# A change to a kernel

A Trainium2 kernel in raw Bass for eight cores. Each change is traced through the code before it is run; then its result is given, and at the end why.

## The inputs

From the reference program:

~~~python
D_MODEL = 1024
BATCH = 1
SEQ = 1024
DEPTH = 1
MIX_WIDTH = D_MODEL
GLA_WIDTH = MIX_WIDTH // 2
GLA_HEADS = 4
GLA_DV = GLA_WIDTH // GLA_HEADS
GLA_DK = GLA_DV // 2
GLA_GATE_RANK = 16
GLA_GATE_NORMALIZER = 16.0
GLA_CHUNK = 64
SB_WIDTH = MIX_WIDTH - GLA_WIDTH
SB_HEAD_DIM = 64
SB_HEADS = SB_WIDTH // SB_HEAD_DIM
SB_BLOCK = 128
MEM_LEN = 256
MEM_HEADS = 4
MEM_HEAD_DIM = D_MODEL // MEM_HEADS
D_FF = -(-8 * D_MODEL // (3 * 256)) * 256
RMS_EPS = 1e-6
GLA_QK_W = GLA_HEADS * GLA_DK
GLA_V_W = GLA_HEADS * GLA_DV
IN_SIZES = (GLA_QK_W, GLA_QK_W, GLA_V_W, GLA_V_W, GLA_GATE_RANK, SB_WIDTH, SB_WIDTH, SB_WIDTH)
D_IN = sum(IN_SIZES)
kernel_name = "hybrid_gla_stickbreaking_memxattn_swiglu"
_drawn_inputs = setup_inputs
def setup_inputs(seed: int = 0) -> dict:
    key = jax.random.key(seed)
    ks = jax.random.split(key, 24)
    f32 = jnp.float32
    def w(k, shape, fan_in):
        return jax.random.normal(k, (DEPTH,) + shape, f32) * (fan_in ** -0.5)
    def gain(k, n):
        return 1.0 + 0.01 * jax.random.normal(k, (DEPTH, n), f32)
    return {
        "x": jax.random.normal(ks[0], (BATCH, SEQ, D_MODEL), f32),
        "mem": jax.random.normal(ks[1], (BATCH, MEM_LEN, D_MODEL), f32),
        "mix_norm_w": gain(ks[2], D_MODEL),
        "w_in": w(ks[3], (D_MODEL, D_IN), D_MODEL),
        "w_gk_up": w(ks[4], (GLA_GATE_RANK, GLA_QK_W), GLA_GATE_RANK),
        "b_gk": 0.1 * jax.random.normal(ks[5], (DEPTH, GLA_QK_W), f32),
        "gla_norm_w": gain(ks[6], GLA_DV),
        "sb_norm_w": gain(ks[7], SB_HEAD_DIM),
        "w_out": w(ks[8], (MIX_WIDTH, D_MODEL), MIX_WIDTH),
        "xattn_norm_w": gain(ks[9], D_MODEL),
        "mem_norm_w": gain(ks[10], D_MODEL),
        "w_mq": w(ks[11], (D_MODEL, D_MODEL), D_MODEL),
        "w_mkv": w(ks[12], (D_MODEL, 2 * D_MODEL), D_MODEL),
        "mq_norm_w": gain(ks[13], MEM_HEAD_DIM),
        "mk_norm_w": gain(ks[14], MEM_HEAD_DIM),
        "w_mo": w(ks[15], (D_MODEL, D_MODEL), D_MODEL),
        "ffn_norm_w": gain(ks[16], D_MODEL),
        "w_gate_up": w(ks[17], (D_MODEL, 2 * D_FF), D_MODEL),
        "w_down": w(ks[18], (D_FF, D_MODEL), D_FF),
    }
def setup_inputs(seed=0):
    import zlib
    import numpy as np
    out = dict(_drawn_inputs(seed))
    spreads = {}
    factors = {'mix_norm_w': 4.708,
     'b_gk': 3.433,
     'gla_norm_w': 8.0,
     'sb_norm_w': 8.0,
     'xattn_norm_w': 8.0,
     'mem_norm_w': 8.0,
     'mq_norm_w': 8.0,
     'mk_norm_w': 8.0,
     'ffn_norm_w': 8.0}
    for name, (base, spread) in spreads.items():
        noise = np.random.default_rng([zlib.crc32(name.encode()), seed]).standard_normal(out[name].shape)
        drawn = base * np.exp(spread * noise) if base else spread * noise
        out[name] = __import__('jax').numpy.asarray(drawn.astype(out[name].dtype))
    for name, factor in factors.items():
        out[name] = (out[name] * factor).astype(out[name].dtype)
    return out
~~~

## The kernel

This version passes the check below. Parts that the changes do not touch are left out, as marked.

~~~python
from contextlib import ExitStack
import concourse.bass as bass
from concourse import mybir
ACT = mybir.ActivationFunctionType
ALU = mybir.AluOpType
AX = mybir.AxisListType
F32 = mybir.dt.float32
F32R = mybir.dt.float32r
BF16 = mybir.dt.bfloat16
CORES = 8
P = 128
SEQ = 1024
D = 1024
KT = D // P
TT = SEQ // P
HALF = 512
# ... lines 17 to 19 left out
GH, GDK, GDV, RANK = 4, 64, 128, 16
SUB = 32
NSUB = P // SUB
GCLAMP = 38.0 * 16.0
MASKED = -1.0e30
SBH, SBD = 8, 64
UNITS = 2 * SBH
# ... lines 27 to 36 stand in the diff
    if _c >= 2:
        PANELS.append((f"dn{_c - 2}", 2))
PANELS += [(f"dn{NCH - 2}", 2), (f"dn{NCH - 1}", 2)]
def piece_table():
    first, n = {}, 0
    for name, count in PANELS:
        first[name] = n
        n += count
    return first, n
FIRST, PIECES = piece_table()
COUNT = dict(PANELS)
def piece_of(name, j):
# ... lines 49 to 65 stand in the diff
HI_AT = [36 + 4 * s for s in range(8)] + [128] + [84, 88] + [96 + 4 * s for s in range(4)]
RAW_SLOT = slots(9, [(a, r) for a, r, _ in EXT])
HI_SLOT = slots(8, [(a, h) for a, _, h in EXT])
def split_engines():
    hi, lo = [], []
    for name, count in PANELS:
        for j in range(count):
            hi.append("dve" if name == "mv0" or name in ("vs", "mq1", "mv1") and j >= 2 else "act")
            lo.append("dve")
    return hi, lo
HI_ON, LO_ON = split_engines()
# ... lines 77 to 91 stand in the diff
        GROUPS.append(("S", 1))
    if _g == 4:
        GROUPS += [("ga0", 5), ("ga1", 6)]
# ... lines 95 to 104 left out
    for name, bank in GROUPS:
        table[name] = (bank, had[bank])
        had[bank] += 1
    return table
BANK = bank_table()
# ... lines 110 to 116 stand in the diff
            n += 1
            count[p] = n
    return group, count
USED_GROUP, USED_COUNT = last_uses()
class Steps:
    def __init__(self, eng, sem):
        self.eng, self.sem, self.done = eng, sem, 0
    def mark(self, ins):
        ins.then_inc(self.sem, 1)
        self.done += 1
        return self.done
    def settle(self, upto=None):
        self.eng.wait_ge(self.sem, upto or self.done)
def build(nc, io):
    with ExitStack() as ctx:
        BASE = 16512
        def at(name, kb, shape, dt=F32):
            return nc.alloc_sbuf_tensor_at(name, shape, dt, offset=BASE + int(kb * 1024))
        def sem(name):
            return ctx.enter_context(nc.semaphore(name))
# ... lines 137 to 139 left out
        X = 68
        xhi = at("xhi", X, [P, KT, SEQ], F32R)
        xraw = at("xraw", X + 32, [P, KT, SEQ])
        xlo = at("xlo", X + 32, [P, KT, SEQ], F32R)
        XN = 132
        xn = [at(f"xn{s}", XN + 4 * s, [P, D]) for s in range(4)]
        xthi = [at(f"xthi{s}", XN + 8 + 4 * s, [P, D], F32R) for s in range(2)]
        xtlo = [at(f"xtlo{s}", XN + 4 * s, [P, D], F32R) for s in range(2)]
        ks = at("ks", XN, [P, 4, SEQ])
# ... lines 149 to 158 stand in the diff
        ylo = at("ylo", G + 8, [P, KT, 256], F32R)
        yhi = at("yhi", G + 16, [P, KT, 256], F32R)
        negm = at("negm", G + 8, [P, P])
        kx = at("kx", G + 16, [P, 2, NSUB, P])
# ... lines 163 to 165 left out
        mraw = at("mraw", G + 8, [P, KT, MEM])
        mlo = at("mlo", G + 8, [P, KT, MEM], F32R)
        mhi = at("mhi", G + 16, [P, KT, MEM], F32R)
# ... lines 169 to 178 stand in the diff
        qT = at("qT", V + 8, [P, KT, P])
        prob = at("prob", V + 12, [P, 4, MEM])
        qsTlo = at("qsTlo", 188, [P, 4, P], F32R)
        qsThi = at("qsThi", 195, [P, 4, P], F32R)
        qsThi_odd = at("qsThi_odd", 192, [P, 4, P], F32R)
        qsTlo_odd = at("qsTlo_odd", 197, [P, 4, P], F32R)
        gout = at("gout", 190, [P, 512])
# ... lines 186 to 192 stand in the diff
        probt = at("probt", XN, [P, 8, P])
        hT = {"b": [at(f"hTb_{n}", XN + 4 + 4 * i, [P, KT, P], F32R) for i, n in enumerate(("hi", "lo"))],
              "a": [at(f"hTa_{n}", X + 44 + 4 * i, [P, KT, P], F32R) for i, n in enumerate(("hi", "lo"))]}
# ... lines 196 to 208 left out
        C = 204.125
        ident = at("ident", C, [P, P])
        ones = at("ones", C + 0.5, [P, P])
# ... lines 212 to 214 left out
        wcols = at("wcols", C + 2, [P, WC_N])
        small = at("small", C + 2.1875, [P, 192])
        ssq, lnv, rstd, rstd8 = small[:, 0:10], small[:, 10:20], small[:, 20:30], small[:, 30:31]
# ... lines 218 to 225 left out
        def bank(name):
            return ps_all[:, BANK[name][0], :]
        bank_full = [sem(f"bank_full{b}") for b in range(8)]
        bank_free = [sem(f"bank_free{b}") for b in range(8)]
        raw_landed = [sem(f"raw_landed{s}") for s in range(len(RAW_AT))]
        hi_made = {e: sem(f"hi_made_{e}") for e in ("act", "dve")}
        lo_made = {e: sem(f"lo_made_{e}") for e in ("dve",)}
# ... lines 233 to 246 stand in the diff
        mem_hi, mem_lo, kcomb_ready, kr_ready, kn_ready = (sem(n) for n in ("mem_hi", "mem_lo", "kcomb_ready", "kr_ready", "kn_ready"))
        sb_brk, sb_att, sb_av = sem("sb_brk"), sem("sb_att"), sem("sb_av")
        o_sq, o_ss, o_r = (sem(n) for n in ("o_sq", "o_ss", "o_r"))
        hT_hi, hT_lo = sem("hT_hi"), sem("hT_lo")
        x2_sq, x2_ss, r2_ready = sem("x2_sq"), sem("x2_ss"), sem("r2_ready")
        q_sq, rq_arg, rq_ln, rq_ready, nb_ready, p_ready = (sem(n) for n in ("q_sq", "rq_arg", "rq_ln", "rq_ready", "nb_ready", "p_ready"))
        x3_sq, x3_ss, r3_ready = sem("x3_sq"), sem("x3_ss"), sem("r3_ready")
        f_gate, f_hi, out_ready = sem("f_gate"), sem("f_hi"), sem("out_ready")
        act_step, dve_step, pool_step = sem("act_step"), sem("dve_step"), sem("pool_step")
        def wait_full(eng, name):
            b, n = BANK[name]
            eng.wait_ge(bank_full[b], n + 1)
        def wait_evacuated(eng, name):
            b, n = BANK[name]
            eng.wait_ge(bank_free[b], n + 1)
        def wait_bank(eng, name):
            b, n = BANK[name]
            if n:
                eng.wait_ge(bank_free[b], n)
        def full(name):
            return bank_full[BANK[name][0]]
        def freed(name):
            return bank_free[BANK[name][0]]
# ... lines 270 to 294 left out
        def _(sp):
            def piece(p):
                s, before = RAW_SLOT[p]
# ... lines 298 to 300 left out
            def pieces(a, b):
                for p in range(a, b):
                    piece(p)
            def tile(n, src):
                if n >= 4:
                    sp.wait_ge(xn_squared, n - 3)
                sp.dma_start(xn[n % 4][:], src).then_inc(xn_landed[n % 4], 16)
            def earlier_tile(t):
                if t < 2:
                    sp.wait_ge(xn_squared, TT + 1 + t)
                else:
                    sp.wait_ge(xn_used, t - 1)
                sp.dma_start(xn[t % 2][:], io["x_n"][t + 1]).then_inc(xn_landed[t % 2], 16)
# ... lines 314 to 330 stand in the diff
            for t in range(2):
                earlier_tile(t)
            pieces(FIRST["ks"], FIRST["ks"] + 4)
# ... lines 334 to 336 left out
            wait_full(sp, "go1")
            sp.dma_start(mraw[:], io["mem_t"]).then_inc(mem_landed, 16)
# ... lines 339 to 371 left out
        def _(pe):
# ... lines 373 to 383 left out
            def token_group(name, group, dst, s_hi, s_lo, per=2, wait_k=None, last_use=True, ks_=range(KT)):
                for k in ks_:
                    p, m_hi, m_lo = panel_k(name, k, per)
                    if k == 0:
                        wait_bank(pe, group)
                    if k % per == 0:
                        split_ready(p)
                    if wait_k is not None:
                        wait_k(k)
                    ins = three(dst, s_hi(k), s_lo(k), m_hi, m_lo, k == 0, k == KT - 1)
                    if k == KT - 1:
                        ins.then_inc(full(group), 1)
                    elif last_use and k % per == per - 1:
                        ins.then_inc(w_used, 1)
            def transposes(group, srcs, wait=True):
                if wait:
                    wait_bank(pe, group)
                for j, src in enumerate(srcs):
                    n = src.shape[0]
                    ins = pe.transpose(bank(group)[0:src.shape[1], j * P:j * P + n], src, ident[0:n, 0:n])
                ins.then_inc(full(group), 1)
# ... lines 405 to 471 stand in the diff
                for k in ks_:
                    p, s_hi, s_lo = panel_k("ks", k, 2)
                    if k == 0:
                        wait_bank(pe, f"ks{g}")
                    if g == 0 and k % 2 == 0:
                        split_ready(p)
                    c, fc = slice(hf * HALF, (hf + 1) * HALF), slice(f * P, (f + 1) * P)
# ... lines 479 to 481 left out
                    if k == KT - 1:
                        ins.then_inc(full(f"ks{g}"), 1)
            for t in range(TT - 1):
                if t in (2, 4):
                    key_group(0, range(0, 5) if t == 2 else range(5, KT))
                if t in (4, 6):
# ... lines 488 to 494 stand in the diff
                        wait_bank(pe, y)
                    ins = three(bank(y)[:, (k % 2) * 256:(k % 2 + 1) * 256], xthi[t % 2][:, kc], xtlo[t % 2][:, kc], ktokhi[:, t, :],
                                ktoklo[:, t, :], t == 0 and k % 2 == 0, t == TT - 2)
                    if t == TT - 2 and k % 2:
                        ins.then_inc(full(y), 1)
# ... lines 500 to 503 left out
            for k in range(KT):
# ... lines 505 to 508 left out
                for pr in range(2):
                    c, fc = slice(pr * 256, (pr + 1) * 256), slice(pr * P, (pr + 1) * P)
# ... lines 511 to 515 left out
            def gla_scores(a, b):
                for n in range(a, b):
                    r, pr, sub = n // (2 * NSUB), n // NSUB % 2, n % NSUB
# ... lines 519 to 550 left out
            def scores(u):
                h, hf = u // 2, u % 2
                r, pr = h % 2, h // 2
# ... lines 554 to 668 left out
            def down(c):
                pe.wait_ge(f_hi, c + 1)
                wait_evacuated(pe, f"hT{c}")
                last = c == NCH - 1
# ... lines 673 to 697 left out
        def _(act):
            st = Steps(act, act_step)
            def high(name, first=0, count=None):
                for j in range(first, COUNT[name] if count is None else first + count):
                    p = piece_of(name, j)
                    if HI_ON[p] == "act":
                        landed(act, p)
                        may_write_hi(act, p)
                        act.activation(w_hi_of(p)[:], raw[RAW_SLOT[p][0]][:], ACT.Identity).then_inc(hi_made["act"], 1)
            def squares(a, b):
                for t in range(a, b):
                    act.wait_ge(xn_landed[t % 4], 16 * (t // 4 + 1))
                    act.activation(xn[t % 4][:], xn[t % 4][:], ACT.Square, accum_out=ssq[:, t:t + 1]).then_inc(xn_squared, 1)
            def inverse_root(dst, ln, src, scale, ready):
                st.mark(act.activation(ln, src, ACT.Ln, bias=EPS, scale=scale))
                st.settle()
                act.activation(dst, ln, ACT.Exp, scale=-0.5).then_inc(ready, 1)
            act.preload_act_table_set("natural_log_exp_and_others")
            act.wait_ge(wcols_landed, 16)
            for k in range(KT):
# ... lines 718 to 794 stand in the diff
            for t in range(2, TT - 1):
                earlier_high(t)
            for b in range(4):
                wait_evacuated(act, f"y{b}")
                act.activation(yhi[:, 2 * b:2 * b + 2, :], yraw[:, 2 * b:2 * b + 2, :], ACT.Identity).then_inc(y_hi, 1)
            act.wait_ge(gx_ready, 1)
            act.activation(kx[:], kx[:], ACT.Exp, scale=1.0 / 16)
            act.activation(qx[:], qx[:], ACT.Exp, scale=1.0 / 16).then_inc(ge_ready, 1)
# ... lines 803 to 841 left out
            def turned_high(which, n):
                buf, g, c = "a" if which in ("mix", "ov") else "b", turned_group(which, n), slice(4 * n, 4 * n + 4)
                if buf == "a":
                    wait_full(act, g)
                    col = (WC_GLA, WC_SB)[n]
                    scale = wcols[:, col:col + 1] if which == "mix" else 1.0
# ... lines 848 to 917 left out
            for n in range(2):
                act.wait_ge(nb_ready, n + 1)
                for h in range(2 * n, 2 * n + 2):
                    ins = act.activation(prob[:, h, :], bank(f"sc{n}")[:, (h % 2) * MEM:(h % 2 + 1) * MEM], ACT.Exp, bias=nb[:, h:h + 1],
                                         scale=rq[:, h:h + 1], accum_out=den[:, h:h + 1])
# ... lines 923 to 953 left out
            def gate(c):
# ... lines 955 to 974 left out
        def _(dve):
            st = Steps(dve, dve_step)
            def low(name, first=0, count=None):
                for j in range(first, COUNT[name] if count is None else first + count):
                    p = piece_of(name, j)
                    if HI_ON[p] == "dve":
                        landed(dve, p)
                        may_write_hi(dve, p)
                        dve.tensor_copy(w_hi_of(p)[:], raw[RAW_SLOT[p][0]][:]).then_inc(hi_made["dve"], 1)
                    if LO_ON[p] == "dve":
                        dve.wait_ge(hi_made[HI_ON[p]], HI_COUNT[p])
                        dve.tensor_tensor(w_lo_of(p)[:], raw[RAW_SLOT[p][0]][:], w_hi_of(p)[:].bitcast(F32),
# ... lines 987 to 1050 stand in the diff
            for t in range(2, TT - 1):
                earlier_low(t)
            def key_tile(g):
                f, c = g // 2, slice((g % 2) * HALF, (g % 2 + 1) * HALF)
                wait_full(dve, f"ks{g}")
                dve.tensor_tensor(ks[:, f, c], bank(f"ks{g}"), rb[:, c], ALU.mult).then_inc(freed(f"ks{g}"), 1)
# ... lines 1057 to 1083 left out
            st.mark(dve.tensor_tensor(qx[:, 1], csum[:, :, P:P + 1].to_broadcast([P, 2, P]), cex, ALU.subtract))
            st.mark(dve.memset(qx[:, 2], 0.0))
            st.settle()
# ... lines 1087 to 1093 stand in the diff
            low("mk0", 0, 2)
            for r in range(2):
                wait_full(dve, f"ga{r}")
                dve.tensor_tensor(at_sb[:, r], bank(f"ga{r}")[:, 0:2 * P].rearrange("p (a i) -> p a i", a=2),
                                  gmask[:].unsqueeze(1).to_broadcast([P, 2, P]), ALU.mult).then_inc(freed(f"ga{r}"), 1)
# ... lines 1099 to 1101 left out
            for h in (0, 2, 1, 3):
                g = gout[:, h * GDV:(h + 1) * GDV]
                ins = dve.scalar_tensor_tensor(out=g, in0=bank(f"go{h % 2}")[:, h // 2 * GDV:(h // 2 + 1) * GDV], scalar=grs[:, h:h + 1],
# ... lines 1105 to 1136 left out
            for u in range(UNITS + 3):
                if u < UNITS:
# ... lines 1139 to 1141 left out
                    before = run[:, a:a + 1] if u % 2 else 1.0
                    scanned[u] = st.mark(dve.tensor_tensor_scan(out=run[:, a + 1:a + HALF + 1], data0=brk[u % 2][:], data1=brk[u % 2][:],
                                                                initial=before, op0=ALU.mult, op1=ALU.bypass))
# ... lines 1145 to 1163 left out
            def turned_low(which, n):
# ... lines 1165 to 1168 left out
                if buf == "a":
# ... lines 1170 to 1172 left out
                    if which == "mix":
                        col = (WC_GLA, WC_SB)[n]
                        ins = dve.scalar_tensor_tensor(out=dst, in0=src, scalar=wcols[:, col:col + 1], in1=high_part, op0=ALU.mult,
                                                       op1=ALU.subtract)
                    else:
                        ins = dve.tensor_tensor(dst, src, high_part, ALU.subtract)
# ... lines 1179 to 1279 left out
def lay_out(inputs):
# ... lines 1281 to 1301 left out
    order = sorted((piece_of(name, j), name, j) for name, count in PANELS for j in range(count))
    weights = np.stack([made[name][j] for _, name, j in order])
    kg = np.concatenate([w_in[:, COL_KG:COL_KG + 256], w_in[:, COL_GK:COL_GK + RANK]], axis=1)
    w_kg = np.ascontiguousarray(kg.reshape(KT, P, 272).transpose(1, 0, 2))
    up = rows(inputs["w_gk_up"])
    gains = [rows(inputs[n]).reshape(-1, P) for n in ("mix_norm_w", "xattn_norm_w", "mem_norm_w", "ffn_norm_w", "gla_norm_w")]
    sb = rows(inputs["sb_norm_w"])
    gains.append(np.concatenate([sb, sb]).reshape(1, P))
    gains += [rows(inputs[n]).reshape(-1, P) for n in ("mq_norm_w", "mk_norm_w", "b_gk")]
# ... lines 1311 to 1317 stand in the diff
    back = rows(inputs["x"])[::-1]
    maps = []
# ... lines 1320 to 1325 left out
def kernel(**inputs):
# ... lines 1327 to 1331 left out
    io = {name: nc.dram_tensor(name, a.shape, F32, kind="ExternalInput").ap() for name, a in maps[0].items()}
    io["out"] = nc.dram_tensor("out", (P, D), F32, kind="ExternalOutput").ap()
# ... lines 1334 to 1337 left out
~~~

## The check

Each version is built for the chip and then run in the instruction-level simulator with its race detector on. The run must end, and the outputs must be finite and agree with the reference within bounds. A version can fail by a data race, a semaphore race, a deadlock, NaN or inf, wrong values, a read of memory that it has not written, or a refusal by the build. The simulator fills memory that was never written with NaN and refuses most reads of bytes that still belong to an earlier tile.

## Change 1, to the kernel above

~~~diff
--- before.py
+++ after.py
@@ -27,10 +27,11 @@
 CHUNK = 256
 NCH = DFF // CHUNK
 PRIOR = SEQ - P
+KG = 256 + RANK
 WARM_UP = 10
 COL_QG, COL_KG, COL_VG, COL_GG, COL_GK, COL_QS, COL_KS, COL_VS = 0, 256, 512, 1024, 1536, 1552, 2064, 2576
 WC_MIX, WC_XA, WC_MEM, WC_FFN, WC_GLA, WC_SB, WC_MQ, WC_MK, WC_BGK, WC_N = 0, 8, 16, 24, 32, 33, 34, 36, 38, 40
-PANELS = [("gg", 4), ("qs", 4), ("qg", 2), ("vs", 4), ("vg", 4), ("ks", 4), ("mk0", 4), ("mk1", 4), ("mv0", 4),
+PANELS = [("vs", 4), ("gg", 4), ("qs", 4), ("qg", 2), ("vg", 4), ("ks", 4), ("mk0", 4), ("mk1", 4), ("mv0", 4),
           ("wo0", 4), ("wo1", 4), ("mq0", 4), ("mq1", 4), ("mv1", 4), ("mo0", 4), ("mo1", 4)]
 for _c in range(NCH):
     PANELS.append((f"gu{_c}", 4))
@@ -49,17 +50,19 @@
     if name in ("gu0", "gu1"):
         return FIRST["gu0"] + j // 2 * 4 + (name == "gu1") * 2 + j % 2
     return FIRST[name] + j
+def released(p):
+    return (FIRST["vg"] - 1, 1, p) if p < FIRST["vs"] + 4 else (p, 0, p)
 def slots(n, extensions):
-    free = [(-1, s) for s in range(n)]
+    free = [((-1, 0, -1), s) for s in range(n)]
     for after, more in extensions:
-        free += [(after, n + m) for m in range(more)]
+        free += [(released(after), n + m) for m in range(more)]
         n += more
     out = []
     for p in range(PIECES):
         before, s = min(free)
         free.remove((before, s))
-        out.append((s, before))
-        free.append((p, s))
+        out.append((s, before[2]))
+        free.append((released(p), s))
     return out
 EXT = [(FIRST["ks"] + 3, 2, 1), (FIRST["wo0"], 4, 2), (FIRST["mo0"], 6, 4)]
 RAW_AT = [0 + 4 * s for s in range(9)] + [120, 124] + [68 + 4 * s for s in range(4)] + [148 + 4 * s for s in range(6)]
@@ -77,15 +80,11 @@
 HI_COUNT = [HI_ON[:p + 1].count(HI_ON[p]) for p in range(PIECES)]
 LO_COUNT = [LO_ON[:p + 1].count(LO_ON[p]) for p in range(PIECES)]
 OUT_PARTS = [(0, 0, HALF), (1, HALF, HALF + CHUNK), (1, HALF + CHUNK, 2 * HALF)]
-GROUPS = [("kg00", 0), ("kg01", 1), ("kg10", 2), ("kg11", 3), ("gk0", 4), ("gk1", 5), ("gg", 6), ("rb0", 7), ("rb1", 4),
-          ("qs", 5), ("gate00", 0), ("gate01", 1), ("gate10", 2), ("gate11", 3), ("qg", 6)]
-for _t in range(TT):
-    if _t == 1:
-        GROUPS += [("qsT", 4), ("qgT", 5)]
-    if _t == TT - 2:
-        GROUPS += [(f"kT{b}", b) for b in range(4)]
-    GROUPS.append((f"vs{_t}", 7 - _t % 2))
-GROUPS += [("vg", 0), ("y0", 4), ("y1", 5), ("y2", 7), ("y3", 6)]
+GROUPS = [(f"kg{_t}", (7, 6, 0, 1, 2, 3, 4, 5)[_t]) for _t in range(TT)]
+GROUPS += [("vs0", 7), ("vs1", 6), ("lrT0", 4), ("lrT1", 5), ("rb0", 2), ("rb1", 3),
+           ("gate00", 0), ("gate01", 1), ("gate10", 4), ("gate11", 5), ("vs2", 7), ("vs3", 6), ("gg", 2), ("vs4", 7),
+           ("kT0", 0), ("kT1", 1), ("kT2", 3), ("kT3", 4), ("vs5", 6), ("qs", 5), ("vs6", 7), ("qg", 2), ("vs7", 6),
+           ("qsT", 5), ("qgT", 2), ("vg", 0), ("y0", 4), ("y1", 5), ("y2", 7), ("y3", 6)]
 for _g in range(8):
     GROUPS.append((f"ks{_g}", (2, 3, 0, 4, 2, 3, 0, 1)[_g]))
     if _g == 2:
@@ -110,7 +109,9 @@
 def last_uses():
     ends = {"vs": f"vs{TT - 1}", "vg": "S", "ks": "ks7", "mk0": "mem1", "mk1": "mem3", "mv0": "mem5", "mv1": "mem7"}
     group, count, n = {}, {}, 0
-    for p, name, j in sorted((piece_of(name, j), name, j) for name, pieces in PANELS for j in range(pieces)):
+    order = sorted((piece_of(name, j), name, j) for name, pieces in PANELS for j in range(pieces))
+    order.sort(key=lambda piece: released(piece[0]))
+    for p, name, j in order:
         if j == COUNT[name] - 1 and name[:2] != "dn":
             group[p] = ends.get(name, name)
         else:
@@ -149,10 +150,13 @@
         kslo = at("kslo", XN, [P, 4, SEQ], F32R)
         kshi = at("kshi", X + 28, [P, 4, SEQ], F32R)
         G = 148
-        kg = at("kg", G, [P, 2, SEQ])
+        kgt = at("kgt", G, [P, TT, 256])
         pre = at("pre", G + 8, [P, 2, SEQ])
         gt = at("gt", G + 16, [P, 2, SEQ])
-        lrt = at("lrt", G + 16, [2 * RANK, SEQ])
+        lr = at("lr", G + 16, [P, TT, RANK])
+        lrs = at("lrs", G + 16.5, [P, TT, RANK])
+        lr3 = at("lr3", G + 17, [P, TT, 3 * RANK], F32R)
+        lrt = at("lrt", G + 20, [3 * RANK, SEQ], F32R)
         ktokhi = at("ktokhi", G + 8, [P, TT - 1, 256], F32R)
         ktoklo = at("ktoklo", G + 16, [P, TT - 1, 256], F32R)
         yraw = at("yraw", G + 8, [P, KT, 256])
@@ -169,10 +173,9 @@
         kraw = at("kraw", G, [P, 2, D])
         V = 172
         vs = at("vs", V, [P, TT, 512])
-        kgraw = at("kgraw", V, [P, KT, 272])
-        kglo = at("kglo", V, [P, KT, 272], F32R)
-        kghi = at("kghi", V + 8.5, [P, KT, 256], F32R)
-        gkhl = at("gkhl", V + 16.5, [P, KT, 32], F32R)
+        kgraw = at("kgraw", V, [P, KT, KG])
+        kglo = at("kglo", V, [P, KT, KG], F32R)
+        kghi = at("kghi", V + 8.5, [P, KT, KG], F32R)
         diag = at("diag", V + 17.5, [P, TT, P])
         xres = at("xres", V, [P, D])
         q_sb = at("q_sb", V + 4, [P, D])
@@ -186,7 +189,9 @@
         vgo = at("vgo", 192, [P, 512])
         qgT = at("qgT", 194, [P, 2, P])
         qtok = at("qtok", 195, [P, 768])
-        wgu2 = at("wgu2", 195, [2 * RANK, 256])
+        kgT = at("kgT", 197, [P, 2, P])
+        wgu = at("wgu", 195, [3 * RANK, 256])
+        wgu_split = at("wgu_split", 196, [3 * RANK, 256], F32R)
         state = at("state", 198, [P, 2, P])
         csum = at("csum", 199, [P, 2, P + 1])
         rb = at("rb", 200.125, [P, SEQ])
@@ -233,14 +238,15 @@
         w_used = sem("w_used")
         wcols_landed, wgu_landed, mem_landed = sem("wcols_landed"), sem("wgu_landed"), sem("mem_landed")
         xres_landed, out_landed = sem("xres_landed"), sem("out_landed")
-        kgw_landed = [sem(f"kgw_landed{j}") for j in range(4)]
+        kgw_landed = [sem(f"kgw_landed{k}") for k in range(KT)]
         x_landed = [sem(f"x_landed{k}") for k in range(KT + 1)]
         xn_landed = [sem(f"xn_landed{s}") for s in range(4)]
         xn_squared, xn_used = sem("xn_squared"), sem("xn_used")
         ones_ready = sem("ones_ready")
         consts_ready, kgw_hi, kgw_lo, x_hi, x_lo = (sem(n) for n in ("consts_ready", "kgw_hi", "kgw_lo", "x_hi", "x_lo"))
         rstd_ready, diag_ready, log_ready, sums_ready = (sem(n) for n in ("rstd_ready", "diag_ready", "log_ready", "sums_ready"))
-        lrt_ready, decay_ready, kdec_ready = sem("lrt_ready"), sem("decay_ready"), sem("kdec_ready")
+        lr3_ready, wgu_hi, wgu_lo, decay_ready, own_keys = (sem(n) for n in ("lr3_ready", "wgu_hi", "wgu_lo", "decay_ready", "own_keys"))
+        kt_made, kt_lo = sem("kt_made"), sem("kt_lo")
         kt_hi, xt_hi, xt_lo, y_hi, y_lo = (sem(n) for n in ("kt_hi", "xt_hi", "xt_lo", "y_hi", "y_lo"))
         qs_hi, qs_apart, ks_hi, ks_lo = (sem(n) for n in ("qs_hi", "qs_apart", "ks_hi", "ks_lo"))
         gx_ready, ge_ready, gm_ready, gr_ready = (sem(n) for n in ("gx_ready", "ge_ready", "gm_ready", "gr_ready"))
@@ -314,17 +320,15 @@
             for k in range(KT):
                 for n, c in enumerate(column_parts(k)):
                     sp.dma_start(xraw[:, k, c], io["x_t"][k][:, c]).then_inc(x_landed[k + KT * n], 16)
-                    if k == 0 and n == 0:
-                        sp.dma_start(wcols[:], io["wcols"]).then_inc(wcols_landed, 16)
-                    if k % 2 == 0 and n == 0:
-                        sp.dma_start(kgraw[:, k:k + 2, :], io["w_kg"][:, k:k + 2, :]).then_inc(kgw_landed[k // 2], 16)
-            sp.dma_start(wgu2[:], io["w_gk_up2"]).then_inc(wgu_landed, 16)
-            for t in range(4):
+                    if n == 0:
+                        if k == 0:
+                            sp.dma_start(wcols[:], io["wcols"]).then_inc(wcols_landed, 16)
+                        sp.dma_start(kgraw[:, k, :], io["w_kg"][:, k, :]).then_inc(kgw_landed[k], 16)
+            sp.dma_start(wgu[:], io["w_gk_up3"]).then_inc(wgu_landed, 16)
+            pieces(FIRST["vs"], FIRST["vs"] + 4)
+            for t in range(TT):
                 tile(t, io["x_n"][t])
-            pieces(0, 4)
-            for t in range(4, TT):
-                tile(t, io["x_n"][t])
-            pieces(4, 13)
+            pieces(FIRST["gg"], 13)
             for t in range(2):
                 tile(TT + t, io["mem_n"][t])
             pieces(13, FIRST["ks"])
@@ -405,67 +409,78 @@
             pe.wait_ge(ones_ready, 1)
             for _ in range(WARM_UP):
                 pe.matmul(bank("rb0")[:, 0:P], ones[:], ones[:], start=True, stop=True)
-            def key_products(k, keys, m, first, last):
-                for hf in range(2):
+            def key_products(k, tokens, keys, first, last):
+                for t in range(TT):
                     if first:
-                        pe.wait_ge(x_hi, hf + 1)
-                    for f in range(2):
-                        c, fc, g = slice(hf * HALF, (hf + 1) * HALF), slice(f * P, (f + 1) * P), f"kg{f}{hf}"
-                        ins = pe.matmul(bank(g), keys[:, k, fc], m[:, k, c], start=first, stop=last, skip_group_check=True)
-                        if last:
-                            ins.then_inc(full(g), 1)
-            def gate_products(k, m, first, last):
-                for hf in range(2):
-                    c, g = slice(hf * HALF, (hf + 1) * HALF), f"gk{hf}"
-                    ins = pe.matmul(bank(g)[0:2 * RANK, :], gkhl[:, k, :], m[:, k, c], start=first, stop=last, skip_group_check=True)
+                        pe.wait_ge(x_hi, 1 + t // 4)
+                    ins = pe.matmul(bank(f"kg{t}")[:, 0:KG], tokens[:, k, t * P:(t + 1) * P], keys[:, k, :], start=first, stop=last,
+                                    skip_group_check=True)
                     if last:
-                        ins.then_inc(full(g), 1)
+                        ins.then_inc(full(f"kg{t}"), 1)
             for k in range(KT):
-                pe.wait_ge(kgw_hi, k // 2 + 1)
+                pe.wait_ge(kgw_hi, k + 1)
                 if k:
                     pe.wait_ge(x_hi, k + 2)
-                key_products(k, kghi, xhi, k == 0, False)
-                pe.wait_ge(kgw_lo, k // 2 + 1)
-                key_products(k, kglo, xhi, False, False)
-                gate_products(k, xhi, k == 0, False)
+                key_products(k, xhi, kghi, k == 0, False)
+                pe.wait_ge(kgw_lo, k + 1)
+                key_products(k, xhi, kglo, False, False)
                 pe.wait_ge(x_lo, k + 1)
-                key_products(k, kghi, xlo, False, k == KT - 1)
-                gate_products(k, xlo, False, k == KT - 1)
+                key_products(k, xlo, kghi, False, k == KT - 1)
             def own(name, group, per=2, width=512, ks_=range(KT), last_use=True):
                 token_group(name, group, bank(group)[:, 0:width], lambda k: xhi[:, k, 0:P], lambda k: xlo[:, k, 0:P], per, ks_=ks_,
                             last_use=last_use)
+            def value_products(t):
+                tk = slice(t * P, (t + 1) * P)
+                token_group("vs", f"vs{t}", bank(f"vs{t}"), lambda k: xhi[:, k, tk], lambda k: xlo[:, k, tk], last_use=t == TT - 1)
+            def ranks_turned():
+                pe.wait_ge(consts_ready, 1)
+                pe.wait_ge(lr3_ready, 1)
+                for hf in range(2):
+                    wait_bank(pe, f"lrT{hf}")
+                    for t in range(4):
+                        ins = pe.transpose(bank(f"lrT{hf}")[0:3 * RANK, t * P:(t + 1) * P], lr3[:, 4 * hf + t, :].bitcast(F32), ident[:])
+                    ins.then_inc(full(f"lrT{hf}"), 1)
+            def rstd_rows():
+                pe.wait_ge(diag_ready, 1)
+                for hf in range(2):
+                    wait_bank(pe, f"rb{hf}")
+                    for t in range(4):
+                        ins = pe.matmul(bank(f"rb{hf}")[:, t * P:(t + 1) * P], ones[:], diag[:, 4 * hf + t, :], start=True, stop=True)
+                    ins.then_inc(full(f"rb{hf}"), 1)
+            def gates():
+                pe.wait_ge(wgu_hi, 1)
+                pe.wait_ge(wgu_lo, 1)
+                for f in range(2):
+                    for hf in range(2):
+                        g = f"gate{f}{hf}"
+                        wait_evacuated(pe, f"lrT{hf}")
+                        wait_bank(pe, g)
+                        pe.matmul(bank(g), wgu_split[:, f * P:(f + 1) * P], lrt[:, hf * HALF:(hf + 1) * HALF], start=True,
+                                  stop=True).then_inc(full(g), 1)
+            def decays_turned():
+                pe.wait_ge(decay_ready, 1)
+                for b in range(4):
+                    transposes(f"kT{b}", [gt[:, pr, t * P:(t + 1) * P] for t in range(2 * b, min(2 * b + 2, TT - 1)) for pr in range(2)])
+            value_products(0)
+            value_products(1)
+            ranks_turned()
+            rstd_rows()
+            gates()
+            value_products(2)
+            value_products(3)
             own("gg", "gg")
-            pe.wait_ge(consts_ready, 1)
-            pe.wait_ge(diag_ready, 1)
-            for hf in range(2):
-                wait_bank(pe, f"rb{hf}")
-                for t in range(4):
-                    ins = pe.matmul(bank(f"rb{hf}")[:, t * P:(t + 1) * P], ones[:], diag[:, 4 * hf + t, :], start=True, stop=True)
-                ins.then_inc(full(f"rb{hf}"), 1)
+            value_products(4)
+            decays_turned()
+            value_products(5)
             own("qs", "qs")
-            pe.wait_ge(wgu_landed, 16)
-            for f in range(2):
-                for hf in range(2):
-                    g = f"gate{f}{hf}"
-                    pe.wait_ge(lrt_ready, hf + 1)
-                    wait_bank(pe, g)
-                    pe.matmul(bank(g), wgu2[:, f * P:(f + 1) * P], lrt[:, hf * HALF:(hf + 1) * HALF], start=True,
-                              stop=True).then_inc(full(g), 1)
+            value_products(6)
             own("qg", "qg", 4, 256)
-            def decayed_keys(b):
-                transposes(f"kT{b}", [gt[:, pr, t * P:(t + 1) * P] for t in range(2 * b, min(2 * b + 2, TT - 1)) for pr in range(2)])
-            for t in range(TT):
-                tk = slice(t * P, (t + 1) * P)
-                if t == 1:
-                    wait_evacuated(pe, "qs")
-                    transposes("qsT", [qtok[:, j * P:(j + 1) * P] for j in range(4)])
-                    wait_evacuated(pe, "qg")
-                    transposes("qgT", [qtok[:, 512 + j * P:512 + (j + 1) * P] for j in range(2)])
-                if t == TT - 2:
-                    pe.wait_ge(kdec_ready, 1)
-                    for b in range(4):
-                        decayed_keys(b)
-                token_group("vs", f"vs{t}", bank(f"vs{t}"), lambda k: xhi[:, k, tk], lambda k: xlo[:, k, tk], last_use=t == TT - 1)
+            value_products(7)
+            wait_evacuated(pe, "qs")
+            transposes("qsT", [qtok[:, j * P:(j + 1) * P] for j in range(4)])
+            wait_evacuated(pe, "qg")
+            pe.wait_ge(own_keys, 1)
+            transposes("qgT", [qtok[:, 512 + j * P:512 + (j + 1) * P] for j in range(2)] + [kgt[:, 0, j * P:(j + 1) * P] for j in range(2)])
             own("vg", "vg", last_use=False)
             def key_group(g, ks_=range(KT)):
                 f, hf = g // 2, g % 2
@@ -488,7 +503,7 @@
                     key_group(1, range(0, 3) if t == 4 else range(3, KT))
                 pe.wait_ge(xt_hi, t + 1)
                 pe.wait_ge(xt_lo, t + 1)
-                wait_evacuated(pe, f"kT{t // 2}")
+                pe.wait_ge(kt_lo, t + 1)
                 for k in range(KT):
                     y, kc = f"y{k // 2}", slice(k * P, (k + 1) * P)
                     if t == 0:
@@ -718,77 +733,81 @@
                 for n, c in enumerate(column_parts(k)):
                     act.wait_ge(x_landed[k + KT * n], 16)
                     act.activation(xhi[:, k, c], xraw[:, k, c], ACT.Identity, scale=wcols[:, WC_MIX + k:WC_MIX + k + 1]).then_inc(x_hi, 1)
-                    if k % 2 == 0 and n == 0:
-                        act.wait_ge(kgw_landed[k // 2], 16)
-                        act.activation(kghi[:, k:k + 2, :], kgraw[:, k:k + 2, 0:256], ACT.Identity)
-                        act.activation(gkhl[:, k:k + 2, 0:RANK], kgraw[:, k:k + 2, 256:272], ACT.Identity).then_inc(kgw_hi, 1)
+                    if n == 0:
+                        act.wait_ge(kgw_landed[k], 16)
+                        act.activation(kghi[:, k, :], kgraw[:, k, :], ACT.Identity).then_inc(kgw_hi, 1)
+            act.wait_ge(wgu_landed, 16)
+            act.activation(wgu_split[:], wgu[:], ACT.Identity).then_inc(wgu_hi, 1)
+            high("vs")
             squares(0, 4)
-            high("gg")
+            for t in range(1, TT, 2):
+                wait_full(act, f"kg{t}")
+                act.activation(lr[:, t, :], bank(f"kg{t}")[:, 256:KG], ACT.Copy)
+                act.activation(kgt[:, t, :], bank(f"kg{t}")[:, 0:256], ACT.Copy).then_inc(freed(f"kg{t}"), 1)
             squares(4, TT)
             act.wait_ge(xn_squared, TT)
             inverse_root(rstd[:, 0:TT], lnv[:, 0:TT], ssq[:, 0:TT], 1.0 / D, rstd_ready)
+            def value_tile(t):
+                wait_full(act, f"vs{t}")
+                act.activation(vs[:, t, :], bank(f"vs{t}"), ACT.Identity, scale=rstd[:, t:t + 1]).then_inc(freed(f"vs{t}"), 1)
+            act.wait_ge(rstd_ready, 1)
+            value_tile(0)
             for hf in range(2):
-                wait_full(act, f"gk{hf}")
-                act.activation(lrt[:, hf * HALF:(hf + 1) * HALF], bank(f"gk{hf}")[0:2 * RANK, :], ACT.Copy).then_inc(freed(f"gk{hf}"), 1)
-            high("qs")
+                wait_full(act, f"lrT{hf}")
+                act.activation(lrt[:, hf * HALF:(hf + 1) * HALF], bank(f"lrT{hf}")[0:3 * RANK, :], ACT.Copy).then_inc(freed(f"lrT{hf}"), 1)
+            value_tile(1)
             for hf in range(2):
                 wait_full(act, f"rb{hf}")
                 act.activation(rb[:, hf * HALF:(hf + 1) * HALF], bank(f"rb{hf}"), ACT.Copy).then_inc(freed(f"rb{hf}"), 1)
-            wait_full(act, "gg")
-            act.activation(gout[:], bank("gg"), ACT.Silu, scale=rstd[:, 0:1]).then_inc(freed("gg"), 1)
-            high("qg")
-            act.preload_act_table_set("natural_log_exp_and_others")
-            high("vs", 0, 2)
             for f in range(2):
                 for hf in range(2):
                     g = f"gate{f}{hf}"
                     wait_full(act, g)
                     act.activation(pre[:, f, hf * HALF:(hf + 1) * HALF], bank(g), ACT.Identity,
                                    bias=wcols[:, WC_BGK + f:WC_BGK + f + 1]).then_inc(freed(g), 1)
-            high("vs", 2)
-            wait_full(act, "qs")
-            act.wait_ge(diag_ready, 1)
-            act.activation(qtok[:, 0:512], bank("qs"), ACT.Identity, scale=rstd8).then_inc(freed("qs"), 1)
-            wait_full(act, "qg")
-            act.activation(qtok[:, 512:768], bank("qg")[:, 0:256], ACT.Identity, scale=rstd8).then_inc(freed("qg"), 1)
+            high("gg", 0, 2)
             for f in range(2):
                 for hf in range(2):
                     wait_evacuated(act, f"gate{f}{hf}")
             st.mark(act.activation(gt[:], pre[:], ACT.Abs))
             st.settle()
             st.mark(act.activation(gt[:], gt[:], ACT.Exp, scale=-1.0))
+            high("gg", 2)
             st.settle()
             act.activation(gt[:], gt[:], ACT.Ln, bias=1.0).then_inc(log_ready, 1)
-            def value_tile(t):
-                wait_full(act, f"vs{t}")
-                act.activation(vs[:, t, :], bank(f"vs{t}"), ACT.Identity, scale=rstd[:, t:t + 1]).then_inc(freed(f"vs{t}"), 1)
-            value_tile(0)
-            wait_full(act, "qsT")
-            act.activation(qsThi[:].rearrange("p j t -> p (j t)"), bank("qsT"), ACT.Identity).then_inc(qs_hi, 1)
-            high("vg", 0, 2)
-            value_tile(1)
+            value_tile(2)
+            value_tile(3)
+            high("qs", 0, 2)
             act.wait_ge(sums_ready, 1)
             act.activation(gt[:, :, 0:PRIOR], gt[:, :, 0:PRIOR], ACT.Exp, scale=1.0 / 16).then_inc(decay_ready, 1)
-            high("vg", 2)
+            high("qs", 2)
+            value_tile(4)
+            for t in range(TT - 1):
+                act.wait_ge(kt_made, t + 1)
+                act.activation(ktokhi[:, t, :], kgt[:, t + 1, :], ACT.Identity).then_inc(kt_hi, 1)
+            wait_full(act, "gg")
+            act.activation(gout[:], bank("gg"), ACT.Silu, scale=rstd[:, 0:1]).then_inc(freed("gg"), 1)
+            act.preload_act_table_set("natural_log_exp_and_others")
+            value_tile(5)
+            high("qg")
+            wait_full(act, "qs")
+            act.wait_ge(diag_ready, 1)
+            act.activation(qtok[:, 0:512], bank("qs"), ACT.Identity, scale=rstd8).then_inc(freed("qs"), 1)
+            value_tile(6)
+            wait_full(act, "qg")
+            act.activation(qtok[:, 512:768], bank("qg")[:, 0:256], ACT.Identity, scale=rstd8).then_inc(freed("qg"), 1)
+            squares(TT, TT + 2)
+            act.wait_ge(xn_squared, TT + 2)
+            inverse_root(rstd[:, TT:TT + 2], lnv[:, TT:TT + 2], ssq[:, TT:TT + 2], 1.0 / D, rstd_ready)
             def earlier_high(t):
                 act.wait_ge(xn_landed[t % 2], 16 * (4 + t // 2))
                 act.activation(xthi[t % 2][:], xn[t % 2][:], ACT.Identity).then_inc(xt_hi, 1)
-            value_tile(2)
-            value_tile(3)
-            squares(TT, TT + 2)
-            act.wait_ge(xn_squared, TT + 2)
-            inverse_root(rstd[:, TT:TT + 2], lnv[:, TT:TT + 2], ssq[:, TT:TT + 2], 1.0 / D, rstd_ready)
-            value_tile(4)
-            value_tile(5)
-            for t in range(TT - 1):
-                if t % 2 == 0:
-                    wait_full(act, f"kT{t // 2}")
-                act.activation(ktokhi[:, t, :], bank(f"kT{t // 2}")[:, (t % 2) * 256:(t % 2 + 1) * 256], ACT.Identity,
-                               scale=rstd[:, t + 1:t + 2]).then_inc(kt_hi, 1)
+            high("vg")
+            value_tile(7)
+            wait_full(act, "qsT")
+            act.activation(qsThi[:].rearrange("p j t -> p (j t)"), bank("qsT"), ACT.Identity).then_inc(qs_hi, 1)
             earlier_high(0)
             earlier_high(1)
-            value_tile(6)
-            value_tile(7)
             high("ks")
             wait_full(act, "vg")
             act.activation(vgo[:], bank("vg"), ACT.Identity, scale=rstd[:, 0:1]).then_inc(freed("vg"), 1)
@@ -987,64 +1006,74 @@
                                           ALU.subtract).then_inc(lo_made["dve"], 1)
             dve.wait_ge(wcols_landed, 16)
             for k in range(KT):
-                if k % 2 == 0:
-                    dve.wait_ge(kgw_hi, k // 2 + 1)
-                    dve.tensor_tensor(kglo[:, k:k + 2, 0:256], kgraw[:, k:k + 2, 0:256], kghi[:, k:k + 2, :].bitcast(F32), ALU.subtract)
-                    dve.tensor_tensor(gkhl[:, k:k + 2, RANK:2 * RANK], kgraw[:, k:k + 2, 256:272], gkhl[:, k:k + 2, 0:RANK].bitcast(F32),
-                                      ALU.subtract).then_inc(kgw_lo, 1)
+                dve.wait_ge(kgw_hi, k + 1)
+                dve.tensor_tensor(kglo[:, k, :], kgraw[:, k, :], kghi[:, k, :].bitcast(F32), ALU.subtract).then_inc(kgw_lo, 1)
                 dve.wait_ge(x_hi, k + 2)
                 dve.scalar_tensor_tensor(out=xlo[:, k, :], in0=xraw[:, k, :], scalar=wcols[:, WC_MIX + k:WC_MIX + k + 1],
                                          in1=xhi[:, k, :].bitcast(F32), op0=ALU.mult, op1=ALU.subtract).then_inc(x_lo, 1)
-            low("gg")
+            dve.wait_ge(wgu_hi, 1)
+            lo_rows = slice(2 * RANK, 3 * RANK)
+            dve.tensor_tensor(wgu_split[lo_rows], wgu[lo_rows], wgu_split[lo_rows].bitcast(F32), ALU.subtract).then_inc(wgu_lo, 1)
+            low("vs")
+            for t in range(0, TT, 2):
+                wait_full(dve, f"kg{t}")
+                dve.tensor_copy(lr[:, t, :], bank(f"kg{t}")[:, 256:KG])
+                dve.tensor_copy(kgt[:, t, :], bank(f"kg{t}")[:, 0:256]).then_inc(freed(f"kg{t}"), 1)
+            dve.wait_ge(rstd_ready, 1)
+            for t in range(TT):
+                wait_evacuated(dve, f"kg{t}")
+            scaled = st.mark(dve.tensor_tensor(lrs[:], lr[:], rstd[:, 0:TT].unsqueeze(2).to_broadcast([P, TT, RANK]), ALU.mult))
+            st.settle(scaled)
+            st.mark(dve.tensor_copy(lr3[:, :, 2 * RANK:3 * RANK], lrs[:]))
+            high_part = st.mark(dve.tensor_copy(lr3[:, :, 0:RANK], lrs[:]))
+            st.settle(high_part)
+            dve.tensor_tensor(lr3[:, :, RANK:2 * RANK], lrs[:], lr3[:, :, 0:RANK].bitcast(F32), ALU.subtract).then_inc(lr3_ready, 1)
             dve.wait_ge(consts_ready, 1)
-            dve.wait_ge(rstd_ready, 1)
             for t in range(TT):
                 dve.tensor_scalar(diag[:, t, :], ident[:], rstd[:, t:t + 1], None, ALU.mult)
             dve.tensor_scalar(rstd8, rstd[:, 0:1], GDK ** -0.5, None, ALU.mult).then_inc(diag_ready, 1)
-            low("qs")
-            for hf in range(2):
-                c = slice(hf * HALF, (hf + 1) * HALF)
-                wait_evacuated(dve, f"rb{hf}")
-                wait_evacuated(dve, f"gk{hf}")
-                dve.tensor_tensor(lrt[:, c], lrt[:, c], rb[0:2 * RANK, c], ALU.mult).then_inc(lrt_ready, 1)
-            for f in range(2):
-                for hf in range(2):
-                    c, g = slice(hf * HALF, (hf + 1) * HALF), f"kg{f}{hf}"
-                    wait_full(dve, g)
-                    dve.tensor_tensor(kg[:, f, c], bank(g), rb[:, c], ALU.mult).then_inc(freed(g), 1)
-            low("qg")
-            low("vs")
+            dve.tensor_scalar(kgt[:, 0, :], kgt[:, 0, :], rstd[:, 0:1], None, ALU.mult).then_inc(own_keys, 1)
+            low("gg")
             dve.wait_ge(log_ready, 1)
             st.mark(dve.scalar_tensor_tensor(out=pre[:], in0=pre[:], scalar=0.0, in1=gt[:], op0=ALU.min, op1=ALU.subtract))
             st.mark(dve.memset(csum[:, :, 0:1], 0.0))
             st.settle()
             st.mark(dve.memset(gt[:, :, 0:1], 0.0))
             for f in range(2):
-                dve.tensor_tensor_scan(out=csum[:, f, 1:P + 1], data0=pre[:, f, 0:P], data1=pre[:, f, 0:P], initial=0.0,
-                                       op0=ALU.add, op1=ALU.bypass)
-            for f in range(2):
                 ins = dve.tensor_tensor_scan(out=gt[:, f, 1:PRIOR], data0=pre[:, f, P:SEQ - 1], data1=pre[:, f, P:SEQ - 1],
                                              initial=0.0, op0=ALU.add, op1=ALU.bypass)
             ins.then_inc(sums_ready, 1)
+            for f in range(2):
+                st.mark(dve.tensor_tensor_scan(out=csum[:, f, 1:P + 1], data0=pre[:, f, 0:P], data1=pre[:, f, 0:P], initial=0.0,
+                                               op0=ALU.add, op1=ALU.bypass))
+            low("qs")
+            def decayed(t):
+                g, tile = f"kT{t // 2}", kgt[:, t + 1, :]
+                wait_full(dve, g)
+                dve.scalar_tensor_tensor(out=tile, in0=tile, scalar=rstd[:, t + 1:t + 2], in1=bank(g)[:, (t % 2) * 256:(t % 2 + 1) * 256],
+                                         op0=ALU.mult, op1=ALU.mult).then_inc(kt_made, 1)
+            def decayed_low(t):
+                wait_full(dve, "kT3")
+                dve.wait_ge(kt_hi, t + 1)
+                ins = dve.tensor_tensor(ktoklo[:, t, :], kgt[:, t + 1, :], ktokhi[:, t, :].bitcast(F32), ALU.subtract)
+                ins.then_inc(kt_lo, 1)
+            for t in range(TT - 1):
+                decayed(t)
+                if t:
+                    decayed_low(t - 1)
+            decayed_low(TT - 2)
+            low("qg")
+            low("vg", 0, 2)
             dve.wait_ge(qs_hi, 1)
             dve.tensor_tensor(qsTlo[:].rearrange("p j t -> p (j t)"), bank("qsT"), qsThi[:].rearrange("p j t -> p (j t)").bitcast(F32),
                               ALU.subtract).then_inc(freed("qsT"), 1)
             wait_full(dve, "qgT")
-            dve.tensor_copy(qgT[:].rearrange("p j t -> p (j t)"), bank("qgT")[:, 0:256]).then_inc(freed("qgT"), 1)
-            low("vg")
-            dve.wait_ge(decay_ready, 1)
-            dve.tensor_tensor(gt[:, :, 0:PRIOR], gt[:, :, 0:PRIOR], kg[:, :, P:SEQ], ALU.mult).then_inc(kdec_ready, 1)
+            dve.tensor_copy(qgT[:].rearrange("p j t -> p (j t)"), bank("qgT")[:, 0:256])
+            dve.tensor_copy(kgT[:].rearrange("p j t -> p (j t)"), bank("qgT")[:, 256:512]).then_inc(freed("qgT"), 1)
+            low("vg", 2)
             def earlier_low(t):
                 dve.wait_ge(xt_hi, t + 1)
                 dve.tensor_tensor(xtlo[t % 2][:], xn[t % 2][:], xthi[t % 2][:].bitcast(F32), ALU.subtract).then_inc(xt_lo, 1)
-            wait_full(dve, "kT3")
-            for t in range(TT - 1):
-                g = f"kT{t // 2}"
-                dve.wait_ge(kt_hi, min(t // 2 * 2 + 2, TT - 1))
-                ins = dve.scalar_tensor_tensor(out=ktoklo[:, t, :], in0=bank(g)[:, (t % 2) * 256:(t % 2 + 1) * 256],
-                                               scalar=rstd[:, t + 1:t + 2], in1=ktokhi[:, t, :].bitcast(F32), op0=ALU.mult, op1=ALU.subtract)
-                if t % 2 or t == TT - 2:
-                    ins.then_inc(freed(g), 1)
             earlier_low(0)
             earlier_low(1)
             low("ks")
@@ -1087,7 +1116,7 @@
             dve.tensor_scalar(kx[:], kx[:], GCLAMP, None, ALU.min)
             dve.tensor_scalar(qx[:, 0], qx[:, 0], GCLAMP, None, ALU.min).then_inc(gx_ready, 1)
             dve.wait_ge(ge_ready, 1)
-            dve.tensor_tensor(kx[:], kx[:], kg[:, :, 0:P].unsqueeze(2).to_broadcast([P, 2, NSUB, P]), ALU.mult)
+            dve.tensor_tensor(kx[:], kx[:], kgT[:].unsqueeze(2).to_broadcast([P, 2, NSUB, P]), ALU.mult)
             dve.tensor_tensor(qx[:, 0:2], qx[:, 0:2], qgT[:].unsqueeze(1).to_broadcast([P, 2, 2, P]), ALU.mult).then_inc(gm_ready, 1)
             key_tile(3)
             key_tile(4)
@@ -1311,7 +1340,7 @@
     wcols = np.ascontiguousarray(np.concatenate(gains).T)
     mem = rows(inputs["mem"])
     shared = {
-        "weights": weights, "w_kg": w_kg, "w_gk_up2": np.ascontiguousarray(np.concatenate([up, up])), "wcols": wcols,
+        "weights": weights, "w_kg": w_kg, "w_gk_up3": np.ascontiguousarray(np.concatenate([up, up, up])), "wcols": wcols,
         "mem_n": np.ascontiguousarray(mem.reshape(2, P, D)),
         "mem_t": np.ascontiguousarray(mem.T.reshape(KT, P, MEM).transpose(1, 0, 2)),
     }
~~~

### Trace

1. The diff in order.
- `KG` = 272; `PANELS` puts `vs` first; `released()` makes vs pieces come free after qg; `slots` and `last_uses` use that order.
- `GROUPS`: banks for kg0..7, lrT, rb, gates, vs, kT, qs, qg, vg and y.
- SBUF: `kgt`, `lr`, `lrs`, `lr3`, `lrt` in G; `kgraw`/`kglo`/`kghi` of 272 columns in V; `kgT`, `wgu`, `wgu_split` at 195 to 198.
- Semaphores: `kgw_landed` ×8, `lr3_ready`, `wgu_hi`, `wgu_lo`, `own_keys`, `kt_made`, `kt_lo`; `lrt_ready` and `kdec_ready` go.
- SP: one kgraw load per k, vs pieces before tiles.
- PE: keys token-major, new order of groups; the y loop waits `kt_lo` instead of `wait_evacuated(kT)`.
- ACT: evacuates odd kg tiles, makes `ktokhi` from `kgt`.
- DVE: even kg tiles, `lr3`, `decayed`, `decayed_low`, `kgT`.
- `gx` uses `kgT`; host array `w_gk_up3` has 48 rows.

2. Space in V. `kgraw` is 8·272·4 = 8704 B, so V..V+8.5; `kghi` covers V+8.5..V+17; `diag` starts at V+17.5. `kglo` lies exactly on `kgraw` and is written elementwise in place. `vs` covers V..V+16 and is first written after `wait_full(act, "vs0")`. PE matmuls complete in program order (the Trainium skill's TensorE page), so every key product has read its operands by then. This closes.

3. Space in G. `kgt` G..G+8; `lr` G+16..16.5; `lrs` to 17; `lr3` 17..18.5; `lrt` 20..24, the last four under `gt`. ACT writes `gt` only after evacuating all four gates, which PE filled from `lrt` after reading `lr3`. `ktokhi` (7 KiB) falls on `pre`: its first write waits `kt_made` ≥ 1, which DVE raises after its scans of `pre`, and DVE is strict FIFO. `ktoklo` falls on `gt`: `decayed_low` has `wait_full(dve, "kT3")`, the last transpose of `gt`. Both close.

4. The key matmul: is `bank(f"kg{t}")[:, 0:KG]` legal? It is 272 fp32 = 1088 B, inside one 2 KiB bank, with 128 stationary columns. Eight groups take eight different banks, so no start flag clears another group's bits. The warm-up writes bank 2 before kg4 starts there on the same engine. Closed.

5. Ranks. `lr3` columns hold high, low and high parts (the last copy is again the rounded value), and `wgu_split` rows 0..31 are high and 32..47 low. The sum is hi·hi + lo·hi + hi·lo. `lrs` is settled by `st.settle(scaled)` and the high part by `st.settle(high_part)`. The row slice starts at partition 32. `wgu_lo` and `wgu_hi` are both waited for in `gates`. Closed.

6. Weight slots. The vs pieces are 0..3, gg 4..7, qs 8..11, qg 12..13, vg 14..17. With 8 high slots, gg fills the other four and qs takes those in turn. `w_used` is raised by gg, qs, qg and then vs7 on PE; `last_uses` sorts with `released`, giving the same order. vg14 and vg15 take the slots of 10 and 11, and vg16 and vg17 those of 12 and 13, so they wait for qs and qg, which PE runs before vg. No cycle there.

7. Banks, by count of `bank_free`. `BANK[name] = (bank, had[bank])`, and `wait_bank` asks for one free per earlier group of that bank.
- Bank 4: kg6 (0), lrT0 (1), gate10 (2), kT3 (3), y0 (4).
- Bank 0: kg2 (0), gate00 (1), kT0 (2), vg (3).
- Bank 1: kg3, gate01, kT1.
- Bank 3: kg5, rb1, kT2.
- Bank 2: kg4, rb0, gg, qg, qgT. Bank 5: kg7, lrT1, gate11, qs, qsT, y1.
First trips: lrT0 waits bank 4 ≥ 1, met by DVE's free of kg6. gate00 waits bank 0 ≥ 1, met by kg2. gate10 waits bank 4 ≥ 2, met by ACT's free of lrT0. kT0 waits bank 0 ≥ 2, met by gate00. kT3 waits bank 4 ≥ 3, met by gate10. All these are reachable.

8. Middle of PE's stream: gg waits bank 2 ≥ 2 (kg4, rb0). vs4 waits bank 7 ≥ 3 (kg0, vs0, vs2); ACT runs `value_tile(2)` before it waits for sums. `decays_turned` waits `decay_ready`, for which ACT needs `sums_ready` and `high("qs", 0, 2)`; the latter needs gg pieces used, and PE issues gg before `decays_turned`. qs waits bank 5 ≥ 3. qg waits bank 2 ≥ 3, the gg free that ACT gives after its `ktokhi` loop; that loop needs `kt_made` up to 7, and DVE gives it once kT banks are full. PE reaches vs7, qsT and qgT.

9. Who frees the kT groups? The removed DVE loop had `if t % 2 or t == TT - 2: ins.then_inc(freed(g), 1)`. The new readers are `decayed`, whose only increment is `.then_inc(kt_made, 1)`, and `decayed_low`, which has `ins.then_inc(kt_lo, 1)` and does not read PSUM. ACT's new loop reads `kgt` and raises only `kt_hi`. The hunk header promises 74 new lines and 74 are printed, so nothing is hidden in it.

10. The consequence at `own("vg", "vg", last_use=False)`: `token_group` at k = 0 calls `wait_bank(pe, "vg")`, i.e. `bank_free[0]` ≥ 3. The increments before it are `freed("kg2")` and `freed("gate00")`, a total of 2. Could something else raise it? The next on bank 0 is the free of vg itself, which ACT gives after `wait_full(act, "vg")`, and then ks2 further along PE's own stream. PE therefore waits for ever. y0 on bank 4 (≥ 4, with only 3 frees) would stop in the same way, and ks1 on bank 3 (≥ 3, with 2).

11. Remaining places. `kgT` (197..198) lies on `qtok[:, 512:768]`; its write follows `wait_full(dve, "qgT")`, and all four transposes are in that group. `qsTlo_odd` also covers 197, and its writer is in left-out lines, so its order against the last read of `kgT` cannot be settled. It would come after the stop in any case. `own_keys` orders `kgt[:, 0]` before its transposes.

12. Weighing: no earlier unordered access or illegal operand turned up. The missing frees of kT0 to kT3 are certain on every schedule and are first met when PE waits on bank 0 for vg. ACT then waits for vg to fill, and the later consumers wait behind them. The forecast is a deadlock.

Verdict before the run: it deadlocks (chance of passing: 3 in 100).

### Result

The version deadlocked.

~~~text
DeadlockException: Deadlock detected!
simulate(): machine quiescent with 28 timeline(s) still parked — deadlock:
  core 0 I-1208: parked on SemWait { wait: SyncWait { sync_type: semaphore, id: 108, ant_name: Some("bank_free0"), wait_mode: sem_ge_imm, wait_value: Some(3), wait_reg: None }, receive_overhead_ns: 12 }
  core 0 I-276: parked on SemWait { wait: SyncWait { sync_type: semaphore, id: 168, ant_name: Some("xn_used"), wait_mode: sem_ge_imm, wait_value: Some(1), wait_reg: None }, receive_overhead_ns: 0 }
  core 0 I-3520: parked on SemWait { wait: SyncWait { sync_type: semaphore, id: 100, ant_name: Some("bank_full0"), wait_mode: sem_ge_imm, wait_value: Some(4), wait_reg: None }, receive_overhead_ns: 8 }
  core 0 I-4346: parked on SemWait { wait: SyncWait { sync_type: semaphore, id: 187, ant_name: Some("xt_hi"), wait_mode: sem_ge_imm, wait_value: Some(3), wait_reg: None }, receive_overhead_ns: 7 }
[cut]
~~~

## Trying a fix

Steps 9 and 10 found it: `bank_free0` is parked at 3, the count `wait_bank(pe, "vg")` needs. `decayed_low` must raise `freed` for kT0 to kT3, also curing banks 1, 3 and 4. That replaces `kt_lo`, since each instruction here carries one increment.

~~~diff
--- before.py
+++ after.py
@@ -247,5 +247,5 @@
         rstd_ready, diag_ready, log_ready, sums_ready = (sem(n) for n in ("rstd_ready", "diag_ready", "log_ready", "sums_ready"))
         lr3_ready, wgu_hi, wgu_lo, decay_ready, own_keys = (sem(n) for n in ("lr3_ready", "wgu_hi", "wgu_lo", "decay_ready", "own_keys"))
-        kt_made, kt_lo = sem("kt_made"), sem("kt_lo")
+        kt_made = sem("kt_made")
         kt_hi, xt_hi, xt_lo, y_hi, y_lo = (sem(n) for n in ("kt_hi", "xt_hi", "xt_lo", "y_hi", "y_lo"))
         qs_hi, qs_apart, ks_hi, ks_lo = (sem(n) for n in ("qs_hi", "qs_apart", "ks_hi", "ks_lo"))
@@ -504,5 +504,5 @@
                 pe.wait_ge(xt_hi, t + 1)
                 pe.wait_ge(xt_lo, t + 1)
-                pe.wait_ge(kt_lo, t + 1)
+                wait_evacuated(pe, f"kT{t // 2}")
                 for k in range(KT):
                     y, kc = f"y{k // 2}", slice(k * P, (k + 1) * P)
@@ -1057,5 +1057,6 @@
                 dve.wait_ge(kt_hi, t + 1)
                 ins = dve.tensor_tensor(ktoklo[:, t, :], kgt[:, t + 1, :], ktokhi[:, t, :].bitcast(F32), ALU.subtract)
-                ins.then_inc(kt_lo, 1)
+                if t % 2 or t == TT - 2:
+                    ins.then_inc(freed(f"kT{t // 2}"), 1)
             for t in range(TT - 1):
                 decayed(t)
~~~

Each kT bank gains exactly one free, after both `decayed` reads and the `ktoklo` writes of its tiles, so vg, y0, ks1 and the later user of bank 1 can start. `decayed_low` waits only for kT3 and `kt_hi`, which PE and ACT supply before vg, so no cycle appears. The y loop gets its old wait back, which covers both tiles. The main risk is a fault hidden until now, such as `kgT` against `qsTlo_odd` in left-out lines. Chance of passing: 85 in 100.

The patched version passed the check.

The run confirms that the missing frees were the fault and that nothing else fails the check; the patched version was not run on a chip. The patch cures it, raising each free later than the last `decayed` read needs. The wait for each tile goes, but y0's `wait_bank` on kT3 already covers all seven. "both `decayed` reads" fails for kT3, which holds one tile. "parked at 3" is the count asked for; `bank_free0` stood at 2.

## Why change 1 failed

The deciding rule comes from the code: `bank_table` numbers every group in its bank, and `wait_bank` asks for one free per earlier group, so each evacuation owes one increment. Before the change the DVE loop that wrote `ktoklo` from PSUM paid it through `freed(g)`. The wait is a real instruction whose count never arrives, so a chip would hang too (not run).

The trace in hindsight. Steps 9 and 10 decided it, and both hold. Step 1 misnames a buffer: the diff multiplies `kx`, not a `gx`, by `kgT`; nothing in the verdict rests on it. The doubt in step 11 about `qsTlo_odd` over `kgT` rests on left-out lines; the patched version leaves both placements alone and ran without a report there, which settles it for the simulator only.

To carry over. When a change moves the reading of a PSUM group to other instructions, recount per bank the increments of its free semaphore against the number of earlier groups that the next user waits for.
